# A change to a kernel

A Trainium2 kernel in raw Bass. Each change is traced through the code before it is run; then its result is given, and at the end why.

## The inputs

From the reference program:

~~~python
D_MODEL = 1024
BATCH = 1
SEQ = 256
DEPTH = 2
N_MIXERS = 4
NORM_EPS = 1e-6
Q_BLOCK = 128
ROPE_THETA = 10000.0
FFN_HIDDEN = -(-(8 * D_MODEL // 3) // 256) * 256
HEAD_DIM = 64
NSA_HEADS = D_MODEL // HEAD_DIM
NSA_GROUPS = 4
NSA_CMP_STRIDE = 16
NSA_CMP_LEN = 2 * NSA_CMP_STRIDE
NSA_CMP_HIDDEN = 4 * HEAD_DIM
NSA_SEL_LEN = 64
NSA_N_SEL = 16
NSA_N_LOCAL = 2
NSA_WINDOW = 512
NSA_IN = NSA_HEADS * HEAD_DIM + 6 * NSA_GROUPS * HEAD_DIM + 3 * NSA_HEADS
MLA_HEADS = D_MODEL // 64
MLA_Q_LORA = 3 * D_MODEL // 8
MLA_KV_LORA = D_MODEL // 4
MLA_NOPE = 64
MLA_ROPE = 32
MLA_V = 64
MLA_IN = MLA_Q_LORA + MLA_KV_LORA + MLA_ROPE
RET_HEADS = D_MODEL // 256
RET_QK = 256
RET_V = 2 * RET_QK
RET_CHUNK = 128
RET_IN = 2 * RET_HEADS * RET_QK + 2 * RET_HEADS * RET_V
SSD_INNER = 2 * D_MODEL
SSD_HEADDIM = 64
SSD_HEADS = SSD_INNER // SSD_HEADDIM
SSD_GROUPS = 4
SSD_STATE = 128
SSD_CONV = 4
SSD_CHUNK = 128
SSD_CONV_CH = SSD_INNER + 2 * SSD_GROUPS * SSD_STATE
~~~

The reference program's inputs, by name, type and shape:

~~~text
x: float32 [1, 256, 1024]
c: float32 [1, 1024]
positions: int32 [1, 256]
ada_w: float32 [2, 1024, 6144]
ada_b: float32 [2, 6144]
norm_mix: float32 [2, 1024]
norm_ffn: float32 [2, 1024]
ffn_w_in: float32 [2, 1024, 5632]
ffn_w_out: float32 [2, 2816, 1024]
nsa_w_in: float32 [1, 1024, 2608]
nsa_q_norm: float32 [1, 64]
nsa_k_norm: float32 [1, 3, 64]
nsa_cmp_pe: float32 [1, 2, 32, 64]
nsa_cmp_w1: float32 [1, 2, 2048, 256]
nsa_cmp_w2: float32 [1, 2, 256, 64]
nsa_w_out: float32 [1, 1024, 1024]
mla_w_in: float32 [1, 1024, 672]
mla_q_a_norm: float32 [1, 384]
mla_kv_a_norm: float32 [1, 256]
mla_w_q_b: float32 [1, 384, 1536]
mla_w_kv_b: float32 [1, 256, 2048]
mla_q_norm: float32 [1, 96]
mla_k_norm: float32 [1, 96]
mla_w_out: float32 [1, 1024, 1024]
ret_w_in: float32 [0, 1024, 6144]
ret_gn_w: float32 [0, 2048]
ret_w_out: float32 [0, 2048, 1024]
ssd_w_in: float32 [0, 1024, 5152]
ssd_conv_w: float32 [0, 4, 3072]
ssd_conv_b: float32 [0, 3072]
ssd_dt_bias: float32 [0, 32]
ssd_a_log: float32 [0, 32]
ssd_d: float32 [0, 32]
ssd_norm: float32 [0, 2048]
ssd_w_out: float32 [0, 2048, 1024]
~~~

## The kernel

This version passes the check below. Parts that the changes do not touch are left out, as marked.

~~~python
from contextlib import ExitStack
import numpy as np
import concourse.bass as bass
from concourse import mybir
F32 = mybir.dt.float32
F32R = mybir.dt.float32r
BF16 = mybir.dt.bfloat16
I32 = mybir.dt.int32
ACT = mybir.ActivationFunctionType
ALU = mybir.AluOpType
X = mybir.AxisListType.X
P = 128
S = 256
T = S // P
D = 1024
KD = D // P
# ... lines 17 to 21 left out
DH = 64
G = 4
R = H // G
STRIDE = 16
CLEN = 32
NCMP = S // STRIDE - 1
# ... lines 28 to 32 left out
QL, KVL, ROT, NOPE = 384, 256, 32, 64
DQ = NOPE + ROT
QU = R * DQ
# ... lines 36 to 40 left out
NSEG = 12
RING = 4
DOWN_AHEAD = 3
ARING = 3
HALF = 1024
# ... lines 46 to 52 stand in the diff
QA0 = KVW0 + 4
GATE0 = QA0 + 4
CMPK0 = GATE0 + 2
QB0 = CMPK0 + 4
CMPV0 = QB0 + 4
# ... lines 58 to 62 left out
KVB1 = INB1 + 4
QB1 = KVB1 + 4
OUT1 = QB1 + 8
# ... lines 66 to 72 stand in the diff
U_DOWN0 = U_UP0 + FU
U_IN1 = U_DOWN0 + 2
U_KVB1 = U_IN1 + 2
U_QB1 = U_KVB1 + 4
U_OUT1 = U_QB1 + 4
U_UP1 = U_OUT1 + 2
# ... lines 79 to 88 stand in the diff
T_QA = _batches(2, "dve")
T_SCK = _batches(1, "act")
T_CK = _batches(1, "dve")
T_QB = _batches(2, "act")
T_SCV = _batches(1, "act")
# ... lines 94 to 101 left out
LATENTS = ((3, 2), (0, 2), (2, 1))
# ... lines 103 to 107 left out
T_O1 = _batches(len(PIECES), "st")
T_HF1 = _batches(len(PIECES), "st")
T_HID1 = _batches(FU, "st")
def count_before(owners, n, who):
    return sum(o == who for o in owners[:n])
# ... lines 113 to 119 stand in the diff
    return count_before(TP_EMPTIED, batch, "st")
VEC_GAIN, VEC_LAT, VEC_PE, VEC_NSA, VEC_QK = 0, 32, 37, 69, 73
N_VECS = 75
def trunk(nc, x_in, c_in, positions, ada_w, ada_b, norm_mix, norm_ffn, ffn_w_in, ffn_w_out,
          nsa_w_in, nsa_q_norm, nsa_k_norm, nsa_cmp_pe, nsa_cmp_w1, nsa_cmp_w2, nsa_w_out,
# ... lines 125 to 127 left out
    with ctx:
        def sb(name, shape, dt, stack=ctx):
            return stack.enter_context(nc.sbuf_tensor(name, shape, dt))
        def sem(name):
            return ctx.enter_context(nc.semaphore(name))
        raw = sb("raw", [P, RING, 2 * HALF], F32)
        w_hi = sb("w_hi", [P, RING, HALF], F32R)
        w_lo = sb("w_lo", [P, RING, HALF], F32R)
        ada_ring = sb("ada_ring", [P, ARING, D], F32)
        ada_rows = sb("ada_rows", [P, 3, AQ], F32)
        ada_bias = sb("ada_bias", [P, 2, AQ], F32)
# ... lines 139 to 145 left out
        scratch = sb("scratch", [P, 2 * D], F32)
        tfull = sb("tfull", [P, 2, 512], F32)
        ident = sb("ident", [P, P], F32)
        ident_b = sb("ident_b", [P, P], BF16)
# ... lines 150 to 156 stand in the diff
        ada_cols = sb("ada_cols", [P, NSEG, KD], F32)
        scale_cols = sb("scale_cols", [P, 4, KD], F32)
# ... lines 159 to 175 left out
        lin = [ctx.enter_context(nc.psum_tensor(f"lin{n}", [P, 512], F32)) for n in range(4)]
        tp = [ctx.enter_context(nc.psum_tensor(f"tp{n}", [P, 512], F32)) for n in range(2)]
        sc = [ctx.enter_context(nc.psum_tensor(f"sc{n}", [P, 512], F32)) for n in range(2)]
        score = [sc[0], sc[1], lin[2], lin[3]]
# ... lines 180 to 186 stand in the diff
            kdup_o = sb("kdup_o", [P, 2, T * G * 2 * DH], F32, nsa)
            q_t = sb("q_t", [P, H // 2, S], F32, nsa)
# ... lines 189 to 221 left out
        sq_keys = [q_flat[:, 1024:1536], q_flat[:, 1536:2048]]
# ... lines 223 to 232 left out
        small_in = sem("small_in")
        x_in_done = sem("x_in_done")
        landed = [sem(f"landed{n}") for n in range(RING)]
        hi_ready = sem("hi_ready")
        lo_ready = sem("lo_ready")
        slot_used = sem("slot_used")
        unit_empty_act = sem("unit_empty_act")
# ... lines 240 to 243 left out
        tp_empty_dve = sem("tp_empty_dve")
        tp_empty = {"act": tp_empty_act, "dve": tp_empty_dve}
# ... lines 246 to 257 stand in the diff
        ada_out = sem("ada_out")
        consts = sem("consts")
        inv_ready = sem("inv_ready")
        part_done = sem("part_done")
        scales_ready = sem("scales_ready")
        squares = sem("squares")
        xn_ready = sem("xn_ready")
        cond_landed = sem("cond_landed")
        cond_turned = sem("cond_turned")
        vec_ones = sem("vec_ones")
        vec_landed = sem("vec_landed")
        vec_turned = sem("vec_turned")
        vec_ready = sem("vec_ready")
        cond_ready = sem("cond_ready")
# ... lines 272 to 303 left out
        def split_sizes(s):
# ... lines 305 to 308 left out
            if QB1 <= s < OUT1:
                return (2 if (s - QB1) % 2 == 0 else 1) * QU
            return HALF
# ... lines 312 to 318 stand in the diff
            return slot[:, first:first + n]
# ... lines 320 to 326 stand in the diff
        def rotate(engine, link, temp, v, heads, factors):
            hw = ROT // 2
# ... lines 329 to 341 left out
        def weight_slot(b):
            s = 2 * b
            slot = raw[:, b % RING, :]
            def cut(k, c):
# ... lines 346 to 351 stand in the diff
            for first, c0 in NSA_UNITS.items():
                if first <= s < first + 4:
                    return columns(nsa_w_in[0], 2 * (s - first), 4, c0, 512), cut(4, 512)
# ... lines 355 to 376 left out
        vectors = [(VEC_GAIN + (2 * layer + j) * KD, KD, 0, P, g[layer].rearrange("(k p) -> k p", p=P))
# ... lines 378 to 385 left out
        smalls = [
# ... lines 387 to 389 left out
        smalls += [(w2[:, b], nsa_cmp_w2[0, b].rearrange("(k p) d -> p k d", p=P)) for b in range(2)]
        smalls += [(pos_i[:], positions[0].rearrange("(t p) -> p t", p=P))]
# ... lines 392 to 406 stand in the diff
            def load_up(layer, first, b, i):
                load(b, i)
                j = b - first
                k0 = 4 * (j % 2)
                slot = raw[:, b % RING, :].rearrange("p (k two c) -> p k two c", k=4, two=2)
                for side in range(2):
# ... lines 413 to 419 stand in the diff
                if b == first:
                    for q in range(2):
                        load_up(layer, first, first + q, None)
                    with sp.Fori(0, (FU - 1) // 2) as i:
# ... lines 424 to 427 left out
                src, dst = weight_slot(b)
                load(b)
                sp.dma_start(dst, src).then_inc(landed[b % RING], 16)
                b += 1
            y = out[0].rearrange("(t p) n -> p t n", p=P)
            for n in range(2):
                for t in range(T):
                    sp.wait_ge(resid, 12 + 2 * n + t + 1)
                    sp.dma_start(y[:, t, 512 * n:512 * n + 512],
                                 x[:, t, 512 * n:512 * n + 512]).then_inc(stored, 16)
            sp.wait_ge(stored, 16 * 2 * T)
        def ada_source(a):
            seg, kt = divmod(a, KD)
# ... lines 441 to 443 left out
        def _(pool):
            steps = [0]
            def link(ins):
                steps[0] += 1
                ins.then_inc(pool_step, 1)
                pool.wait_ge(pool_step, steps[0])
# ... lines 450 to 454 left out
            def issue_bias(seg):
                layer, s6 = divmod(seg, 6)
                if seg in POOL_SEGS:
                    pool.dma_start(acc_of(seg)[0:1, :],
                                   ada_b[layer:layer + 1, s6 * D:(s6 + 1) * D]).then_inc(acc_bias, 16)
                    return
                n = rows_by_pe(seg)
                if n >= 2:
                    pool.wait_ge(ada_biased, n - 1)
                for j in range(4):
# ... lines 465 to 488 stand in the diff
                last = nc.gpsimd.affine_select(
# ... lines 490 to 496 stand in the diff
                if a + ARING < NSEG * KD:
                    if a // KD not in POOL_SEGS:
                        pool.wait_ge(ada_used, chunks_by_pe(a + 1))
                    issue(a + ARING)
            def accumulate(seg):
# ... lines 502 to 506 left out
                pool.wait_ge(acc_bias, 16 * (POOL_SEGS.index(seg) + 1))
# ... lines 508 to 539 left out
        def _(act):
# ... lines 541 to 543 left out
            def link(ins):
                steps[0] += 1
                ins.then_inc(act_step, 1)
                act.wait_ge(act_step, steps[0])
# ... lines 548 to 554 left out
            def high_to(n):
                while made[0] < n:
                    high(made[0])
                    made[0] += 1
            def unit_done(s_end):
                act.wait_ge(slot_used, s_end)
            def squares_of_x(k, n, tiles=range(T)):
                for t in tiles:
                    if k == 0:
                        act.wait_ge(x_in_done, 16)
# ... lines 565 to 569 left out
            def scaled_high(batch, k0, nk, scale, shift=None):
                m = stationary_number(batch)
                parity = scaled_count[0] % 2
                scaled_count[0] += 1
                act.wait_ge(tp_filled, batch + 1)
                if m >= 2:
                    act.wait_ge(st_ready, m - 1)
                for k in range(nk):
                    src = tp[batch % 2][:, k * S:(k + 1) * S]
                    dst = tfull[:, parity, k * S:(k + 1) * S]
                    if shift is None:
                        ins = nc.scalar.activation(dst, src, ACT.Copy, scale=scale[:, k:k + 1])
                    else:
                        ins = nc.scalar.activation(dst, src, ACT.Identity, scale=scale[:, k:k + 1],
                                                   bias=shift[:, k:k + 1])
                link(ins)
# ... lines 586 to 592 stand in the diff
            def high_from_tp(batch, dst):
                act.wait_ge(tp_filled, batch + 1)
                nc.scalar.activation(dst, tp[batch % 2][:], ACT.Copy).then_inc(st_high, 1)
            def output_high(batch0):
                for m, (k0, nk) in enumerate(PIECES):
                    act.wait_ge(tp_filled, batch0 + m + 1)
                    nc.scalar.activation(st_hi[:, k0:k0 + nk, :].rearrange("p k s -> p (k s)"),
                                         tp[(batch0 + m) % 2][:, 0:nk * S], ACT.Copy).then_inc(st_high, 1)
            def attention(n_items, item0, tp0, prob_b, prob_tb):
                for n in range(n_items + 2):
                    if n < n_items:
# ... lines 604 to 608 left out
                        for t in range(T):
                            w = (t + 1) * P
                            c0 = t * P
# ... lines 612 to 621 left out
            def feed_forward(up, down, unit0, tp0):
                def unit(u, i=None):
# ... lines 624 to 637 left out
                    act.wait_ge(slot_used, at(i, up + 4 * u + 4, 8))
# ... lines 639 to 646 left out
                unit(FU - 1)
                made[0] = down + 4
# ... lines 649 to 671 stand in the diff
                    if sq is not None:
                        w = sq.shape[1] // T
                        nc.scalar.activation(sq[:, t * w:(t + 1) * w], bank[:, 0:w], ACT.Square)
                    ev = nc.scalar.activation(dst[:, t, c0:c0 + n], bank[:, 0:n], ACT.Copy)
                ev.then_inc(unit_empty_act, 1)
# ... lines 677 to 680 left out
            def compressed_hidden(b, unit, s_end):
                high_to(s_end + 4)
                unit_done(s_end)
                nc.scalar.activation(tfull[:, 0, b * CH:(b + 1) * CH], lin[2 * (unit % 2)][:, 0:CH],
                                     ACT.Silu).then_inc(unit_empty_act, 1)
            def before_norm(s, k, column_halves=False):
                if not column_halves:
                    high_to(s + 2)
                squares_of_x(k, 0)
                squares_of_x(k, 1, [0])
# ... lines 691 to 698 stand in the diff
                act.wait_ge(tp_empty_act, b + 1)
                for odd in range(2):
                    src = kv_t[64 * odd:64 * odd + 64, b, :].rearrange("p (j s) -> p j s", j=2)
                    act.dma_start(z[0:64, b, odd::2, :], src).then_inc(z_done, 16)
                    act.dma_start(z[64:128, b, odd::2, 0:S - 1], src[:, :, 1:S]).then_inc(z_done, 16)
# ... lines 704 to 760 left out
            def latents(u, s_end, parts):
# ... lines 762 to 764 left out
                c0 = (QL, 0)[u]
# ... lines 766 to 773 left out
            def latent_high(m):
                k0, nk = LATENTS[m]
# ... lines 776 to 830 left out
        def _(dve):
# ... lines 832 to 834 left out
            def link(ins):
                steps[0] += 1
                ins.then_inc(dve_step, 1)
                dve.wait_ge(dve_step, steps[0])
# ... lines 839 to 842 left out
            def low_to(n):
                while made[0] < n:
                    low(made[0])
                    made[0] += 1
# ... lines 847 to 866 left out
            def normalise_x():
                counts["squares"] += 2 * T
                dve.wait_ge(squares, counts["squares"])
                link(nc.vector.tensor_tensor(stat[:, 0, 0:T], stat[:, 0, 0:T], stat[:, 0, T:2 * T], ALU.add))
                reciprocal_roots(T, [(T, D)])
                for n in range(2):
                    for t in range(T):
                        ins = nc.vector.tensor_scalar(
                            scratch[:, t * D + 512 * n:t * D + 512 * n + 512], x[:, t, 512 * n:512 * n + 512],
                            stat[:, 3, t:t + 1], None, ALU.mult)
                    ins.then_inc(xn_ready, 1)
            def scaled_low(k0, nk):
                m = counts["scaled"]
                counts["scaled"] += 1
                counts["st"] += 1
                dve.wait_ge(st_high, counts["st"])
                nc.vector.tensor_tensor(
                    st_lo[:, k0:k0 + nk, :], tfull[:, m % 2, 0:nk * S].rearrange("p (k s) -> p k s", k=nk),
                    st_hi[:, k0:k0 + nk, :].bitcast(F32), ALU.subtract).then_inc(st_ready, 1)
            def modulated(s):
                low_to(s + 2)
                for m, (k0, nk) in enumerate(PIECES):
                    scaled_low(k0, nk)
                    if 1 <= m < 3:
                        low_to(s + 2 + m)
            def low_from_tp(batch, hi, lo, i=None):
                counts["st"] += 1
                dve.wait_ge(st_high, at(i, counts["st"], 2))
# ... lines 895 to 904 stand in the diff
            def ada_columns(seg):
                dve.wait_ge(ada_red, ada_at(seg))
                if seg in POOL_SEGS:
                    nc.vector.tensor_copy(ada_cols[:, seg, :], sc[seg % 2][:, 0:KD]).then_inc(ada_out, 1)
                else:
                    nc.vector.tensor_copy(ada_cols[:, seg, :].rearrange("p (j h) -> p j h", h=2),
                                          sc[seg % 2][:, 256:512].rearrange(
                                              "p (h j r) -> p j h r", h=2, r=32)[:, :, :, 0]).then_inc(ada_out, 1)
            def ada_row(seg, row):
                dve.wait_ge(ada_red, ada_at(seg))
                nc.vector.tensor_copy(gate_rows[:, row, 0:512], sc[0][:])
                nc.vector.tensor_copy(gate_rows[:, row, 512:D], sc[1][:]).then_inc(ada_out, 1)
            def modulation(norm, scale_seg):
                dve.wait_ge(ada_out, ada_at(scale_seg))
                link(nc.vector.tensor_scalar(scale_cols[:, norm, :], ada_cols[:, scale_seg, :], 1.0, None,
                                             ALU.add))
                nc.vector.tensor_tensor(scale_cols[:, norm, :], scale_cols[:, norm, :],
                                        gain_cols[:, norm, :], ALU.mult).then_inc(scales_ready, 1)
# ... lines 923 to 962 left out
            def feed_forward(up, down, unit0, tp0, at_start=lambda: None, at_end=lambda: None):
                st0 = counts["st"]
                def unit(u, i=None):
                    for q in range(4):
                        s = up + 4 * u + 4 + q
                        if q == 2 and (u > 0 or i is not None):
                            batch = tp0 + u - 1
                            dve.wait_ge(st_high, at(i, st0 + u, 2))
                            cols = bass.ds(at(i, (u - 1) * 512, 1024), 512)
                            nc.vector.tensor_tensor(hid_lo[:, cols], tp[batch % 2][:],
                                                    hid_hi[:, cols].bitcast(F32),
                                                    ALU.subtract).then_inc(st_ready, 1)
                        low(s, i)
                    for t in range(T):
                        dve.wait_ge(silu_ready, at(i, silu0 + T * u + t + 1, 2 * T))
                        ins = nc.vector.tensor_tensor(hid[:, u % 2, t, :], silu_a[:, u % 2, t, :],
                                                      lin[2 * ((unit0 + u) % 2) + t][:, HU:2 * HU], ALU.mult)
                    ins.then_inc(unit_empty_dve, 1)
# ... lines 981 to 992 left out
                low_to(down + 5)
                counts["st"] = st0 + FU - 1
                low_from_tp(tp0 + FU - 1, hid_hi[:, (FU - 1) * 512:FU * 512], hid_lo[:, (FU - 1) * 512:FU * 512])
# ... lines 996 to 1011 stand in the diff
            def normed_keys(b, c0):
                link(nc.vector.tensor_reduce(stat[:, 0, 0:T * G], sq_keys[b].rearrange(
                    "p (n d) -> p n d", d=DH), X, ALU.add))
                reciprocal_roots(T * G, [(T * G, DH)])
                src = proj[:, :, c0:c0 + G * DH].rearrange("p t (g d) -> p t g d", g=G)
                dst = kdup_o[:, b, :].rearrange("p (t g u d) -> p t g u d", t=T, g=G, u=2)
# ... lines 1018 to 1022 left out
            def blocks(b):
# ... lines 1024 to 1027 left out
                for g in range(G):
                    zg = z[:, b, g, :].rearrange("p (c m u) -> p u m c", u=2, m=CM // 2)
                    for hm in range(2):
                        src = zg[:, 0, :, hm:hm + NCMP]
# ... lines 1032 to 1040 left out
            def scaled_copy(batch, dst, gain):
                dve.wait_ge(tp_filled, batch + 1)
                nc.vector.tensor_scalar(dst, tp[batch % 2][:], gain, None, ALU.mult).then_inc(tp_empty_dve, 1)
            def normed_queries(half_of):
                c0 = half_of * D // 2
                link(nc.vector.tensor_reduce(stat[:, 0, 0:T * 8], sq_queries[half_of].rearrange(
                    "p (n d) -> p n d", d=DH), X, ALU.add))
                reciprocal_roots(T * 8, [(T * 8, DH)])
                src = proj[:, :, c0:c0 + D // 2].rearrange("p t (h d) -> p t h d", d=DH)
# ... lines 1050 to 1057 stand in the diff
            low_to(12)
            dve.wait_ge(unit_empty_act, 2)
            normed_keys(0, 1536)
            low_to(16)
            blocks(0)
            dve.wait_ge(unit_empty_act, 3)
# ... lines 1064 to 1071 left out
            dve.wait_ge(unit_empty_act, U_QA + 1)
# ... lines 1073 to 1294 left out
            for pair in range(2):
# ... lines 1296 to 1306 left out
                for j in range(2):
                    u = 2 * pair + j
                    src = q_tok[:, :, QU * u:QU * u + QU].rearrange("p t (h d) -> p t h d", h=R)
# ... lines 1310 to 1347 left out
        def _(pe):
            xn = [0]
            def three(bank, a_h, a_l, w_h, w_l, first, last):
                nc.tensor.matmul(bank, a_h, w_h, start=first, stop=False)
                nc.tensor.matmul(bank, a_h, w_l, start=False, stop=False)
                return nc.tensor.matmul(bank, a_l, w_h, start=False, stop=last)
# ... lines 1354 to 1365 left out
            def transposes(batch, pieces, rows=P):
                wait_tp(batch)
                for n, src in enumerate(pieces):
                    ins = nc.tensor.transpose(tp[batch % 2][0:rows, n * P:(n + 1) * P], src, ident[:])
                ins.then_inc(tp_filled, 1)
            def last_unit(unit, s0):
                wait_unit(unit)
                for tiles, slots in ((range(T), (0, 1)), ((0,), (2, 3)), ((1,), (2, 3))):
                    for q in slots:
                        s = s0 + q
                        pe.wait_ge(lo_ready, s + 1)
                        for j, k in enumerate(FOUR[q]):
                            for t in tiles:
                                ah, al = stationary(k)[t]
# ... lines 1380 to 1386 left out
            def unit(unit, s0, slots, n, lhs, wait_st=None, chunk_after=()):
# ... lines 1388 to 1390 left out
                for q, kts in enumerate(slots):
                    s = s0 + q
                    pe.wait_ge(lo_ready, s + 1)
# ... lines 1394 to 1402 left out
                    ins.then_inc(slot_used, 1)
                    if q in chunk_after:
                        ada_chunk()
            def stationary(k):
                return [(st_hi[:, k, t * P:(t + 1) * P], st_lo[:, k, t * P:(t + 1) * P]) for t in range(T)]
            FOUR = [[0, 1], [2, 3], [4, 5], [6, 7]]
            def next_tokens():
# ... lines 1410 to 1416 stand in the diff
                                        for k in range(k0, k0 + nk) for t in range(T)])
            def o_batch(o):
                def batch(batch0, m):
                    k0, nk = PIECES[m]
# ... lines 1421 to 1423 left out
            def st_wait(batch0, batch):
                def wait(k):
                    for m, (k0, nk) in enumerate(PIECES):
                        if k == k0:
                            pe.wait_ge(st_ready, stationary_number(batch0) + m + 1)
                            if m + 2 < len(PIECES):
                                batch(batch0, m + 2)
                return wait
            def rows_product(seg, kt, chunk):
                for j in range(4):
                    ins = nc.tensor.matmul(sc[seg % 2][32 * j:32 * j + 32, 0:AQ], cond_b[:, kt, :],
                                           chunk[:, AQ * j:AQ * j + AQ], start=(kt == 0), stop=(kt == KD - 1))
                return ins
            next_chunk = [EARLY * KD]
            def ada_chunk():
                a = next_chunk[0]
                seg, kt = divmod(a, KD)
                n = a - EARLY * KD
                if kt == 0:
                    pe.wait_ge(ada_biased, rows_by_pe(seg - 1))
                    if seg == 9:
                        pe.wait_ge(ada_out, ada_at(8))
                pe.wait_ge(ada_landed[n % ARING], 16 * (n // ARING + 1))
                rows_product(seg, kt, ada_ring[:, n % ARING, :]).then_inc(ada_used, 1)
                next_chunk[0] += 1
                while next_chunk[0] // KD in POOL_SEGS:
                    next_chunk[0] += KD
            def ada_turned(seg):
                pe.wait_ge(ada_biased, rows_by_pe(seg + 1))
                for h in range(2):
                    ins = nc.tensor.transpose(sc[seg % 2][:, 256 + h * P:256 + (h + 1) * P],
                                              ada_rows[:, seg % 3, h * P:(h + 1) * P], ident[:])
                ins.then_inc(ada_red, 1)
# ... lines 1457 to 1516 left out
            def feed_forward(up, down, unit0, tp0, tp_h, at_start=lambda: None, at_end=lambda: None,
# ... lines 1518 to 1555 left out
                def down_product(k, ns, tiles=range(T)):
                    for t in tiles:
                        c0 = k * S + t * P
# ... lines 1559 to 1565 left out
                for k in range(DOWN_AHEAD):
                    pe.wait_ge(lo_ready, down + k + 1)
                    pe.wait_ge(st_ready, hid0 + k // 2 + 1)
                    down_product(k, [0])
                wait_unit(unit0 + FU + 1)
                for k in range(FK - RING):
                    if k < DOWN_AHEAD:
                        down_product(k, [1]).then_inc(slot_used, 1)
                    else:
                        pe.wait_ge(lo_ready, down + k + 1)
                        pe.wait_ge(st_ready, hid0 + k // 2 + 1)
                        down_product(k, range(2)).then_inc(slot_used, 1)
# ... lines 1578 to 1581 left out
                for k in range(FK - RING, FK):
                    pe.wait_ge(lo_ready, down + k + 1)
                    pe.wait_ge(st_ready, hid0 + k // 2 + 1)
                    ins = down_product(k, [0])
                ins.then_inc(part_done, 1)
                for k in range(FK - RING, FK):
                    ins = down_product(k, [1], [0])
# ... lines 1589 to 1628 stand in the diff
                    transposes(T_K + 2 * b + m, [kdup_o[:, b, t * 512 + g * P:t * 512 + (g + 1) * P]
                                                 for g in (2 * m, 2 * m + 1) for t in range(T)])
            def transposed_queries(part, batch0):
# ... lines 1632 to 1635 left out
            def transposed_hidden(b, batch):
                pe.wait_ge(unit_empty_act, (U_CMPK, U_CMPV)[b] + 1)
                transposes(batch, [tfull[:, 0, (2 * b + j) * P:(2 * b + j + 1) * P] for j in range(2)])
            def compressed(b, batch, hidden_batch):
# ... lines 1640 to 1642 left out
                    ins = nc.tensor.matmul(tp[batch % 2][:, 0:DH], sc_t[:, (2 * b + k) * P:(2 * b + k + 1) * P],
                                           w2[:, b, k, :], start=(k == 0), stop=(k == 1))
# ... lines 1645 to 1650 stand in the diff
                q, j = divmod(k, 4)
                s = GATE0 + q
                if j == 0:
                    pe.wait_ge(lo_ready, s + 1)
# ... lines 1655 to 1659 left out
                if j == 3:
                    ins.then_inc(slot_used, 1)
            compress(0, U_CMPK, CMPK0, None, EACH)
            wait_tp(T_G)
            pe.wait_ge(unit_empty_act, U_GATE + 1)
# ... lines 1665 to 1668 left out
            unit(U_QB, QB0, FOUR, 512, stationary, None, EACH)
            transposed_queries(0, T_QA)
            def keys_of_hidden(k):
                if k == 8:
# ... lines 1673 to 1679 stand in the diff
            next_tokens()
            transposes(T_KC, [scratch[:, 2 * DH:4 * DH]])
# ... lines 1682 to 1698 left out
            def compressed_values(n):
                if n == 2:
# ... lines 1701 to 1703 left out
                    for j in range(8):
                        t, pair, u = j // 4, j // 2 % 2, j % 2
# ... lines 1706 to 1724 left out
            def nsa_v(n, t):
                g, b, h = item_head(n)
                c0 = 1792 + 512 * b + g * DH
# ... lines 1728 to 1746 left out
            def latent_transposes(m):
                k0, nk = LATENTS[m]
# ... lines 1749 to 1819 left out
~~~

## The check

Each version is built for the chip and then run in the instruction-level simulator with its race detector on. The run must end, and the outputs must be finite and agree with the reference within bounds. A version can fail by a data race, a semaphore race, a deadlock, NaN or inf, wrong values, a read of memory that it has not written, or a refusal by the build. The simulator fills memory that was never written with NaN and refuses most reads of bytes that still belong to an earlier tile. The race detector takes semaphore waits and drains, with what follows from them, as order. Queue order serves between TensorE's matmuls and transposes, except in the row-tile case below; on another engine it does not order a compute instruction's write after an earlier compute instruction's read, whatever the distance. It also counts as data races, when nothing orders them, two engines on one PSUM bank and 32-partition quadrant, reads included; two matmuls from different row tiles of one tiling mode into one bank and quadrant; and two Pool instructions in which different Q7 cores both read or both write the same 16 partitions, the cores being counted from each operand's start partition. A wait on an engine's compute instruction covers its earlier compute instructions. Most reads of SBUF or PSUM bytes last written under another tensor's name are refused, padding included.

## Change 1, to the kernel above

~~~diff
--- before.py
+++ after.py
@@ -46,7 +46,8 @@
 AQ = D // 4
 EARLY = 2
 POOL_SEGS = (5, 6, 7, 8, 11)
-ADA_ORDER = (0, 1, 3, 4, 2, 5, 6, 7, 8, 9, 10, 11)
+ADA_ORDER = (3, 4, 2, 5, 6, 7, 8, 9, 10, 11)
+BLOCKS = D // AQ
 KVC0 = 0
 KVS0 = KVC0 + 4
 KVW0 = KVS0 + 4
@@ -66,7 +67,7 @@
 UP1 = OUT1 + 8
 DOWN1 = UP1 + 4 * FU
 END = DOWN1 + FK
-NSA_UNITS = {KVC0: 1024, KVS0: 1536, KVW0: 2048, QA0: 0, QB0: 512}
+NSA_UNITS = {KVW0: 2048, QA0: 0, QB0: 512}
 UNIT_EMPTIED = ["act"] * 8 + ["dve"] * (2 + FU + 2) + ["act"] * 10 + ["dve"] * (2 + FU + 2)
 U_KVC, U_KVS, U_KVW, U_QA, U_GATE, U_CMPK, U_QB, U_CMPV = range(8)
 U_OUT0, U_UP0 = 8, 10
@@ -79,10 +80,11 @@
 U_DOWN1 = U_UP1 + FU
 TP_EMPTIED = []
 PIECES = ((0, 1), (1, 1), (2, 2), (4, 2), (6, 2))
+FIRST_PIECES = ((0, 2), (2, 2), (4, 2), (6, 2))
 def _batches(n, *who):
     TP_EMPTIED.extend(who[i % len(who)] for i in range(n))
     return len(TP_EMPTIED) - n
-T_H0 = _batches(len(PIECES), "st")
+T_H0 = _batches(len(FIRST_PIECES), "st")
 T_KVC = _batches(2, "act")
 T_K = _batches(4, "act")
 T_G = _batches(1, "act")
@@ -113,7 +115,7 @@
 def ada_at(seg):
     return ADA_ORDER.index(seg) + 1
 def rows_by_pe(seg):
-    return sum(s not in POOL_SEGS for s in range(seg))
+    return sum(s not in POOL_SEGS for s in range(EARLY, seg))
 def chunks_by_pe(a):
     return sum(n // KD not in POOL_SEGS for n in range(EARLY * KD, a))
 def stationary_number(batch):
@@ -150,7 +152,9 @@
         ones = sb("ones", [P, P], F32)
         tri = sb("tri", [P, P], BF16)
         cmp_mask = sb("cmp_mask", [P, T, H // 2 * CP], BF16)
-        cond_rows = sb("cond_rows", [KD, P], F32)
+        first_rows = sb("first_rows", [4 * KD, P], F32)
+        first_cols = sb("first_cols", [P, 3 * KD], F32)
+        group_heads = sb("group_heads", [P, 1], F32)
         cond_b = sb("cond_b", [P, KD, 32], F32)
         vec_rows = sb("vec_rows", [P, P], F32)
         vec_cols = sb("vec_cols", [P, N_VECS], F32)
@@ -180,7 +184,7 @@
         CMP_BANKS = [lin[2], lin[3], lin[0], lin[1]]
         first_mods = ExitStack()
         with first_mods:
-            ada_first = sb("ada_first", [P, KD, 2 * D], F32, first_mods)
+            ada_first = sb("ada_first", [P, BLOCKS, 2, KD, AQ], F32, first_mods)
         nsa = ExitStack()
         with nsa:
             proj = sb("proj", [P, T, QKV], F32, nsa)
@@ -246,12 +250,16 @@
         st_high = sem("st_high")
         st_ready = sem("st_ready")
         ada_landed = [sem(f"ada_landed{n}") for n in range(ARING)]
-        first_landed = [sem(f"first_landed{n}") for n in range(KD)]
+        first_landed = [sem(f"first_landed{n}") for n in range(2 * BLOCKS)]
+        first_summed = sem("first_summed")
+        first_rowed = sem("first_rowed")
+        first_turned = sem("first_turned")
+        first_scaled = sem("first_scaled")
+        ident_ready = sem("ident_ready")
         bias_zero = sem("bias_zero")
         bias_landed = [sem(f"bias_landed{n}") for n in range(2)]
         acc_bias = sem("acc_bias")
         ada_used = sem("ada_used")
-        ada_summed = sem("ada_summed")
         ada_biased = sem("ada_biased")
         acc_pool = sem("acc_pool")
         ada_red = sem("ada_red")
@@ -312,7 +320,7 @@
         def raw_part(s):
             n = split_sizes(s)
             slot = raw[:, (s // 2) % RING, :]
-            if KVB1 <= s < QB1:
+            if s < KVW0 or KVB1 <= s < QB1:
                 v = slot.rearrange("p (k c) -> p k c", k=2)
                 return v[:, :, (s % 2) * 512:(s % 2 + 1) * 512]
             first = 0 if s % 2 == 0 else (split_sizes(s - 1))
@@ -320,7 +328,7 @@
         def part_of(buf, s):
             n = split_sizes(s)
             v = buf[:, s % RING, 0:n]
-            if KVB1 <= s < QB1:
+            if s < KVW0 or KVB1 <= s < QB1:
                 return v.rearrange("p (k c) -> p k c", k=2)
             return v
         q_factors = [cs_q[:, n] for n in range(4)]
@@ -346,6 +354,8 @@
                 return slot[:, 0:k * c].rearrange("p (k c) -> p k c", k=k)
             def columns(w, k0, k, c0, c):
                 return w.rearrange("(k p) n -> p k n", p=P)[:, k0:k0 + k, c0:c0 + c]
+            if s < KVW0:
+                return columns(nsa_w_in[0], s, 2, 1024, D), cut(2, D)
             for which, first in ((0, CMPK0), (1, CMPV0)):
                 if first <= s < first + 4:
                     return columns(nsa_cmp_w1[0, which], 4 * (s - first), 8, 0, CH), cut(8, CH)
@@ -392,15 +402,18 @@
         N_SMALL = 16 * len(smalls)
         @block.sync
         def _(sp):
-            sp.dma_start(cond_rows[:], c_in[0].rearrange("(k p) -> k p", p=P)).then_inc(cond_landed, 16)
-            for a in range(KD):
-                pair, seg = divmod(a, 2)
-                src = ada_w[0].rearrange("(k p) n -> p k n", p=P)[:, 2 * pair:2 * pair + 2,
-                                                                  seg * D:(seg + 1) * D]
-                sp.dma_start(ada_first[:, a, :].rearrange("p (k n) -> p k n", k=2),
-                             src).then_inc(first_landed[a], 16)
-                if a == 3:
-                    sp.dma_start(x[:], x_in[0].rearrange("(t p) n -> p t n", p=P)).then_inc(x_in_done, 16)
+            firsts = (c_in[0], norm_mix[0], ada_b[0, 0:D], ada_b[0, D:2 * D])
+            for n, src in enumerate(firsts):
+                sp.dma_start(first_rows[n * KD:(n + 1) * KD, :],
+                             src.rearrange("(k p) -> k p", p=P)).then_inc(cond_landed, 16)
+            sp.dma_start(x[:], x_in[0].rearrange("(t p) n -> p t n", p=P)).then_inc(x_in_done, 16)
+            for j in range(BLOCKS):
+                for seg in (1, 0):
+                    c0 = seg * D + AQ * j
+                    sp.dma_start(ada_first[:, j, seg], ada_w[0].rearrange("(k p) n -> p k n", p=P)[
+                        :, :, c0:c0 + AQ]).then_inc(first_landed[2 * j + seg], 16)
+                src, dst = weight_slot(j)
+                sp.dma_start(dst, src).then_inc(landed[j], 16)
             def load(b, i=None):
                 if b >= RING or i is not None:
                     sp.wait_ge(lo_ready, at(i, 2 * (b - RING) + 2, 8))
@@ -413,7 +426,7 @@
                     c0 = at(i, HU * (j // 2), 2 * HU)
                     src = up_view[layer][:, k0:k0 + 4, side, bass.ds(c0, HU)]
                     sp.dma_start(slot[:, :, side, :], src).then_inc(landed[b % RING], 16)
-            b = 0
+            b = BLOCKS
             while b < END // 2:
                 layer = 0 if b < UP1 // 2 else 1
                 first = (UP0, UP1)[layer] // 2
@@ -465,24 +478,21 @@
                     c0 = s6 * D + AQ * j
                     pool.dma_start(ada_bias[32 * j:32 * j + 1, n % 2, :],
                                    ada_b[layer:layer + 1, c0:c0 + AQ]).then_inc(bias_landed[n % 2], 16)
-            ins = nc.gpsimd.memset(ada_bias[:], 0.0)
-            ins.then_inc(bias_zero, 1)
-            pool.wait_ge(bias_zero, 1)
-            for seg in range(EARLY):
-                issue_bias(seg)
+            link(nc.gpsimd.memset(ident[:], 0.0))
+            nc.gpsimd.affine_select(out=ident[:], in_=ident[:], compare_op=ALU.not_equal, fill=1.0, base=0,
+                                    pattern=[[-1, P]], channel_multiplier=1).then_inc(ident_ready, 1)
+            nc.gpsimd.memset(ada_bias[:], 0.0).then_inc(bias_zero, 1)
             for n in range(ROT // 2):
                 f = float(np.float32(np.float64(10000.0) ** (-2.0 * n / ROT)))
                 ins = nc.gpsimd.memset(inv[:, n:n + 1], f)
             ins.then_inc(inv_ready, 1)
             nc.gpsimd.memset(ones[:], 1.0)
-            nc.gpsimd.memset(ident[:], 0.0)
             nc.gpsimd.memset(ident_b[:], 0.0)
             nc.gpsimd.memset(tri[:], 0.0)
             nc.gpsimd.memset(v_cmp[:], 0.0)
             link(nc.gpsimd.memset(cmp_mask[:], 0.0))
-            for t in (ident, ident_b):
-                nc.gpsimd.affine_select(out=t[:], in_=t[:], compare_op=ALU.not_equal, fill=1.0, base=0,
-                                        pattern=[[-1, P]], channel_multiplier=1)
+            nc.gpsimd.affine_select(out=ident_b[:], in_=ident_b[:], compare_op=ALU.not_equal, fill=1.0, base=0,
+                                    pattern=[[-1, P]], channel_multiplier=1)
             nc.gpsimd.affine_select(out=tri[:], in_=tri[:], compare_op=ALU.is_ge, fill=MASKED,
                                     base=0, pattern=[[-1, P]], channel_multiplier=1)
             for t in range(T):
@@ -490,7 +500,14 @@
                     out=cmp_mask[:, t, :], in_=cmp_mask[:, t, :], compare_op=ALU.is_ge, fill=MASKED,
                     base=t * P - CLEN + 1, pattern=[[0, H // 2], [-STRIDE, CP]], channel_multiplier=1)
             last.then_inc(consts, 1)
-            pool.wait_ge(first_landed[KD - 3], 16)
+            pool.wait_ge(vec_ones, 1)
+            for r0, nr, c0, nc_, src in vectors:
+                pool.dma_start(vec_rows[r0:r0 + nr, c0:c0 + nc_], src).then_inc(vec_landed, 16)
+            with nc.allow_non_contiguous_dma(reason="vectors laid out over partitions"):
+                for dst, src in smalls:
+                    pool.dma_start(dst, src).then_inc(small_in, 16)
+            pool.wait_ge(bias_zero, 1)
+            pool.wait_ge(first_landed[2 * BLOCKS - 4], 16)
             for a in range(EARLY * KD, EARLY * KD + ARING):
                 issue(a)
             def issue_next(a):
@@ -586,7 +603,7 @@
                 nc.scalar.activation(st_hi[:, k0:k0 + nk, :], tfull[:, parity, 0:nk * S].rearrange(
                     "p (k s) -> p k s", k=nk), ACT.Copy).then_inc(st_high, 1)
             def modulated(norm, batch0, shift_seg):
-                act.wait_ge(scales_ready, norm + 1)
+                act.wait_ge(scales_ready, norm)
                 for m, (k0, nk) in enumerate(PIECES):
                     scaled_high(batch0 + m, k0, nk, scale_cols[:, norm, k0:k0 + nk],
                                 ada_cols[:, shift_seg, k0:k0 + nk])
@@ -649,23 +666,17 @@
                 high_to(down + 5)
                 high_from_tp(tp0 + FU - 1, hid_hi[:, (FU - 1) * 512:FU * 512])
                 high_to(down + FK)
-            act.wait_ge(vec_ones, 1)
-            for r0, nr, c0, nc_, src in vectors[:4]:
-                act.dma_start(vec_rows[r0:r0 + nr, c0:c0 + nc_], src).then_inc(vec_landed, 16)
             act.wait_ge(cond_turned, 1)
             nc.scalar.activation(cond_b[:], lin[2][:, 0:KD].unsqueeze(2).broadcast_to([P, KD, 32]),
                                  ACT.Silu).then_inc(cond_ready, 1)
-            for r0, nr, c0, nc_, src in vectors[4:]:
-                act.dma_start(vec_rows[r0:r0 + nr, c0:c0 + nc_], src).then_inc(vec_landed, 16)
             squares_of_x(0, 0)
             squares_of_x(0, 1)
-            with nc.allow_non_contiguous_dma(reason="vectors laid out over partitions"):
-                for dst, src in smalls:
-                    act.dma_start(dst, src).then_inc(small_in, 16)
-            high_to(4)
-            modulated(0, T_H0, 0)
-            def empty_unit(unit, s_end, dst, c0, n, sq=None):
-                high_to(s_end + 4)
+            for m, (k0, nk) in enumerate(FIRST_PIECES):
+                high_to(2 * m + 2)
+                act.wait_ge(first_scaled, m + 1)
+                scaled_high(T_H0 + m, k0, nk, scale_cols[:, 0, k0:k0 + nk], ada_cols[:, 0, k0:k0 + nk])
+            def empty_unit(unit, s_end, dst, c0, n, sq=None, ahead=4):
+                high_to(s_end + ahead)
                 unit_done(s_end)
                 for t in range(T):
                     bank = lin[2 * (unit % 2) + t]
@@ -691,8 +702,8 @@
                 high_to(s + 2)
                 squares_of_x(k, 1, [1])
                 high_to(s + 4)
-            empty_unit(U_KVC, KVC0 + 4, proj, 1024, 512)
-            empty_unit(U_KVS, KVS0 + 4, proj, 1536, 512, sq_keys[0])
+            empty_unit(U_KVC, KVW0 - 1, proj, 1024, 512)
+            empty_unit(U_KVS, KVW0, proj, 1536, 512, sq_keys[0], 3)
             for b in range(2):
                 act.wait_ge(tp_filled, T_KVC + b + 1)
                 nc.scalar.activation(kv_t[:, b, :], tp[(T_KVC + b) % 2][:], ACT.Copy).then_inc(tp_empty_act, 1)
@@ -895,10 +906,7 @@
                 nc.vector.tensor_tensor(lo, tp[batch % 2][:], hi.bitcast(F32), ALU.subtract).then_inc(st_ready, 1)
             def ada_biases(seg):
                 n = rows_by_pe(seg)
-                if seg < EARLY:
-                    dve.wait_ge(ada_summed, seg + 1)
-                else:
-                    dve.wait_ge(ada_used, chunks_by_pe((seg + 1) * KD))
+                dve.wait_ge(ada_used, chunks_by_pe((seg + 1) * KD))
                 dve.wait_ge(bias_landed[n % 2], 64 * (n // 2 + 1))
                 nc.vector.tensor_tensor(ada_rows[:, seg % 3, :], sc[seg % 2][:, 0:AQ], ada_bias[:, n % 2, :],
                                         ALU.add).then_inc(ada_biased, 1)
@@ -996,16 +1004,39 @@
             nc.vector.memset(vec_rows[:], 1.0).then_inc(vec_ones, 1)
             nc.vector.memset(kc_t[64:128, 0], 0.0)
             nc.vector.memset(kc_t[0:64, 1], 0.0)
+            dve.wait_ge(cond_ready, 1)
+            link(nc.vector.tensor_copy(first_cols[:], lin[2][:, KD:4 * KD]))
+            shift_bias, scale_bias = first_cols[:, KD:2 * KD], first_cols[:, 2 * KD:3 * KD]
+            nc.vector.tensor_scalar(scale_bias, scale_bias, 1.0, None, ALU.add)
+            dve.wait_ge(ident_ready, 1)
+            link(nc.vector.tensor_reduce(group_heads[:], ident[:].rearrange("p (g r) -> p g r", r=32)[:, :, 0],
+                                         X, ALU.add))
+            def block_rows(j):
+                dve.wait_ge(first_summed, j + 1)
+                if j > 0:
+                    dve.wait_ge(first_turned, j)
+                nc.vector.tensor_copy(ada_rows[:, 0, :], sc[0][:, 0:AQ])
+                nc.vector.tensor_copy(ada_rows[:, 1, :], sc[1][:, 0:AQ]).then_inc(first_rowed, 1)
+            def block_columns(j):
+                dve.wait_ge(first_turned, j + 1)
+                k = slice(2 * j, 2 * j + 2)
+                nc.vector.tensor_tensor(ada_cols[:, 0, k], sc[0][:, AQ:AQ + 2], shift_bias[:, k], ALU.add)
+                link(nc.vector.tensor_tensor(scale_cols[:, 0, k], sc[1][:, AQ:AQ + 2], scale_bias[:, k], ALU.add))
+                nc.vector.tensor_tensor(scale_cols[:, 0, k], scale_cols[:, 0, k], first_cols[:, k],
+                                        ALU.mult).then_inc(first_scaled, 1)
+            normalise_x()
+            block_rows(0)
+            block_columns(0)
+            for m, (k0, nk) in enumerate(FIRST_PIECES):
+                low_to(2 * m + 1)
+                scaled_low(k0, nk)
+                low_to(2 * m + 2)
+                if m + 1 < BLOCKS:
+                    block_rows(m + 1)
+                    block_columns(m + 1)
             dve.wait_ge(vec_turned, 1)
-            nc.vector.tensor_copy(vec_cols[:], lin[3][:, 0:N_VECS]).then_inc(vec_ready, 1)
-            normalise_x()
-            ada_biases(0)
-            ada_biases(1)
-            ada_columns(0)
-            ada_columns(1)
+            nc.vector.tensor_copy(vec_cols[:], sc[0][:, AQ + 2:AQ + 2 + N_VECS]).then_inc(vec_ready, 1)
             dve.wait_ge(vec_ready, 1)
-            modulation(0, 1)
-            modulated(0)
             nc.vector.tensor_scalar(nsa_gains[:, 0:1], nsa_gains[:, 0:1], float(DH ** -0.5), None,
                                     ALU.mult).then_inc(scale_in_gain, 1)
             dve.wait_ge(scale_in_gain, 1)
@@ -1050,8 +1081,7 @@
                 nc.vector.tensor_tensor(src, src, stat[:, 3, 0:T * 8].rearrange(
                     "p (t h) -> p t h", t=T).unsqueeze(3).broadcast_to([P, T, 8, DH]),
                     ALU.mult).then_inc(xn_ready, 1)
-            low_to(8)
-            dve.wait_ge(ada_summed, EARLY)
+            dve.wait_ge(first_summed, BLOCKS)
             nc.vector.memset(k_even[64:128], 0.0)
             nc.vector.memset(k_odd[0:64], 0.0)
             link(nc.vector.memset(scratch[:], 0.0))
@@ -1410,7 +1440,7 @@
                 xn[0] += 1
                 pe.wait_ge(xn_ready, xn[0])
             def x_batch(batch0, m):
-                k0, nk = PIECES[m]
+                k0, nk = (FIRST_PIECES if batch0 == T_H0 else PIECES)[m]
                 if k0 in (0, KD // 2):
                     next_tokens()
                 transposes(batch0 + m, [scratch[:, t * D + k * P:t * D + (k + 1) * P]
@@ -1589,40 +1619,69 @@
                 ins.then_inc(part_done, 1)
                 for k in range(FK - RING, FK):
                     down_product(k, [1], [1]).then_inc(slot_used, 1)
-            pe.wait_ge(consts, 1)
-            pe.wait_ge(cond_landed, 16)
-            nc.tensor.transpose(lin[2][:, 0:KD], cond_rows[:], ident[0:KD, 0:KD]).then_inc(cond_turned, 1)
-            pe.wait_ge(vec_landed, 16 * len(vectors))
-            nc.tensor.transpose(lin[3][:, 0:P], vec_rows[:], ident[:]).then_inc(vec_turned, 1)
+            pe.wait_ge(ident_ready, 1)
+            pe.wait_ge(cond_landed, 16 * 4)
+            nc.tensor.transpose(lin[2][:, 0:4 * KD], first_rows[:], ident[0:4 * KD, 0:4 * KD]).then_inc(cond_turned, 1)
             pe.wait_ge(cond_ready, 1)
-            def first_mods_product(a):
-                pair, seg = divmod(a, 2)
-                pe.wait_ge(first_landed[a], 16)
-                for part in range(2):
-                    ins = rows_product(seg, 2 * pair + part, ada_first[:, a, part * D:(part + 1) * D])
-                if pair == KD // 2 - 1:
-                    ins.then_inc(ada_summed, 1)
-            for a in range(6):
-                first_mods_product(a)
+            def block_product(j):
+                if j > 0:
+                    pe.wait_ge(first_scaled, j)
+                for seg in (1, 0):
+                    pe.wait_ge(first_landed[2 * j + seg], 16)
+                    for kt in range(KD):
+                        g = 32 * (kt % 4)
+                        ins = nc.tensor.matmul(sc[seg][g:g + 32, 0:AQ], cond_b[:, kt, :],
+                                               ada_first[:, j, seg, kt, :], start=(kt < 4), stop=(kt >= 4))
+                ins.then_inc(first_summed, 1)
+            def block_turned(j):
+                pe.wait_ge(first_rowed, j + 1)
+                for seg in (1, 0):
+                    for h in range(2):
+                        ins = nc.tensor.matmul(sc[seg][:, AQ + h:AQ + h + 1], ada_rows[:, seg, h * P:(h + 1) * P],
+                                               group_heads[:], start=True, stop=True)
+                ins.then_inc(first_turned, 1)
+            def first_slot(q, unit, kts):
+                s = 2 * q + unit
+                pe.wait_ge(lo_ready, s + 1)
+                for j in kts:
+                    k = 2 * q + j
+                    for t, (ah, al) in enumerate(stationary(k)):
+                        ins = three(lin[2 * unit + t][:], ah, al, w_hi[:, s % RING, 512 * j:512 * j + 512],
+                                    w_lo[:, s % RING, 512 * j:512 * j + 512], k == 0, k == KD - 1)
+                return ins
+            block_product(0)
             x_batch(T_H0, 0)
             x_batch(T_H0, 1)
-            for a in range(6, KD):
-                first_mods_product(a)
-            ada_turned(0)
-            ada_turned(1)
+            block_turned(0)
+            for q in range(BLOCKS):
+                pe.wait_ge(st_ready, stationary_number(T_H0) + q + 1)
+                if q + 2 < BLOCKS:
+                    x_batch(T_H0, q + 2)
+                first_slot(q, 0, (0, 1)).then_inc(slot_used, 1)
+                if q + 1 < BLOCKS:
+                    block_product(q + 1)
+                    first_slot(q, 1, (0,))
+                    block_turned(q + 1)
+                else:
+                    pe.wait_ge(first_scaled, BLOCKS)
+                    pe.wait_ge(vec_landed, 16 * len(vectors))
+                    nc.tensor.transpose(sc[0][:, AQ + 2:AQ + 2 + P], vec_rows[:], ident[:]).then_inc(vec_turned, 1)
+                    first_slot(q, 1, (0,))
+                first_slot(q, 1, (1,)).then_inc(slot_used, 1)
             KT16 = [[0, 1, 2, 3], [4, 5, 6, 7], [8, 9, 10, 11], [12, 13, 14, 15]]
             def compress(b, u, s0, among=None, chunk_after=()):
                 pe.wait_ge(a_ready, b + 1)
                 unit(u, s0, KT16, CH, lambda k: [(a_hi[:, k, :], a_lo[:, k, :])], among, chunk_after)
             EACH = range(4)
-            unit(U_KVC, KVC0, FOUR, 512, stationary, st_wait(T_H0, x_batch), (2, 3))
-            unit(U_KVS, KVS0, FOUR, 512, stationary, None, EACH)
-            pe.wait_ge(unit_empty_act, 1)
-            for b in range(2):
-                c0 = 1024 + 256 * b
-                transposes(T_KVC + b, [proj[:, t, c0 + P * j:c0 + P * (j + 1)]
-                                       for j in range(2) for t in range(T)])
-            unit(U_KVW, KVW0, FOUR, 512, stationary, None, EACH)
+            def latent_keys(k):
+                if k == 2:
+                    for b in range(2):
+                        c0 = 1024 + 256 * b
+                        transposes(T_KVC + b, [proj[:, t, c0 + P * j:c0 + P * (j + 1)]
+                                               for j in range(2) for t in range(T)])
+            unit(U_KVW, KVW0, FOUR, 512, stationary, latent_keys, EACH)
+            ada_chunk()
+            ada_chunk()
             def transposed_keys(b):
                 next_tokens()
                 for m in range(2):
@@ -1645,6 +1704,8 @@
                 ins.then_inc(tp_filled, 1)
             transposed_keys(0)
             unit(U_QA, QA0, FOUR, 512, stationary, None, EACH)
+            ada_chunk()
+            ada_chunk()
             transposed_keys(1)
             wait_unit(U_GATE)
             for k in range(KD):
@@ -1673,7 +1734,7 @@
                     transposed_hidden(0, T_SCK)
                 elif k == 12:
                     compressed(0, T_CK, T_SCK)
-            compress(1, U_CMPV, CMPV0, keys_of_hidden, (0, 1))
+            compress(1, U_CMPV, CMPV0, keys_of_hidden, EACH)
             transposed_queries(1, T_QB)
             ada_turned(3)
             transposed_hidden(1, T_SCV)
~~~

### Trace

1. Hunks in order.
- Constants: `ADA_ORDER` loses segments 0 and 1; `BLOCKS` = 4; `NSA_UNITS` loses KVC0 and KVS0; `FIRST_PIECES` has four pairs, so `T_H0` has 4 tp batches; `rows_by_pe` counts from `EARLY`.
- Buffers: `first_rows`, `first_cols`, `group_heads` added, `cond_rows` removed; `ada_first` reshaped. Semaphores `first_summed/rowed/turned/scaled` and `ident_ready` added, `ada_summed` removed.
- Slots 0 to 7: `raw_part`, `part_of`, `weight_slot` use two k rows, of 1024 columns in `weight_slot`.
- SP: four row loads, x, then blocks with their weights; `b` starts at 4.
- Pool: ident first, bias issue removed, vector and small DMAs moved here.
- ACT: `scales_ready` threshold drops by one, first modulation per block, `empty_unit` gains `ahead`.
- DVE: `block_rows`, `block_columns`, `vec_cols` read from sc[0].
- PE: `pe.wait_ge(consts, 1)` removed; block products on sc[0] and sc[1], `first_slot` on lin[0..3]; chunks and T_KVC transposes moved.

2. Sizes. `ada_first` is 4*2*8*256 = 16384 floats per partition, as before (8*2048). The small buffers grow by about 100 bytes, so no sum is needed.

3. Weights. For b = j, s = 2j, `columns(nsa_w_in[0], s, 2, 1024, D)` takes k rows 2j and 2j+1 and columns 1024 to 2047. `part_of` takes half s%2, so even s is KVC and odd s is KVS. `first_slot(q, unit, ...)` reads s = 2q+unit at 512*j, into lin[0..1] or lin[2..3]. k = 0 starts and k = 7 stops. These indices agree.

4. Column sums. Quadrant g gets kt = g/32 with start and kt = g/32+4 with stop. The Trainium skill's PSUM page gives `first_mm` a zero region of bank by written quadrants, so the other quadrants keep their sums. All contractions span 128 partitions, so there are column tiles but no differing row tiles. `group_heads` is 1 at partitions 0, 32, 64 and 96; its matmul adds the four partials into column 256+h.

5. Biases and gain. lin[2] holds c, gain, shift bias and scale bias in columns 0-7, 8-15, 16-23 and 24-31. `first_cols` copies 8 to 31, so gain is 0:8, shift 8:16 and scale 16:24, as `block_columns` reads them. The copy follows `cond_ready`, so ACT and DVE do not read the bank together. PE first writes lin[2] again after `block_product(1)`, which waits `first_scaled` 1, later on DVE than the copy.

6. Does sc collide? j=0: product, `first_summed` 1, DVE copies, `first_rowed` 1, `block_turned(0)`, `first_turned` 1, DVE columns, `first_scaled` 1, product 1. A middle j=2 waits `first_scaled` 2 and DVE waits `first_turned` 2 before rewriting `ada_rows`. After j=3 PE waits `first_scaled` 4 and transposes into sc[0][:, 258:386]. Every handover on sc has a wait.

7. Could `ada_chunk` for segment 2 meet the `vec_cols` read of sc[0]? Its `ada_biased` threshold is now 0. It follows slot 8, for which PE waits `lo_ready` 9. DVE reaches `low(8)` only in `low_to(12)`, after the vec copy and its `vec_ready` wait. That closes it.

8. Deadlock in the first loop. ACT m=2 needs `high(5)`, hence by the ring slot_used 2. PE gives that after `block_turned(1)`, which needs `first_rowed` 2, which DVE gives in m=0. st_ready 1, 2, 3 and 4 serve q = 0 to 3. `x_batch(2)` and `(3)` need batches 0 and 1 emptied, which st_ready 1 and 2 show. No cycle appears.

9. KVC unit. `unit_done(7)` is the increment of `first_slot(3, 0, ...)`, the seventh. `block_product(3)` precedes it on PE, so writes to `proj`, which may overlay `ada_first`, are ordered. DVE's memsets of `scratch` and `k_even` wait `first_summed` 4, after `x_batch(3)` at q=1 and all products. `latent_keys` needs unit 0 emptied; `unit(U_KVW)` reuses lin[0] and its opening lines are left out, but the bank reuse needs that same wait.

10. Chunk totals. Before: 2+4+4+4+4+4+2 = 24. After: 6+6+4+4+4 = 24, all before `ada_turned(3)`. Segment 2 ends in QA slot 1 instead of KVW slot 1; DVE has passed `low_to(16)` before its hidden lines, so QA can run. The places of `ada_biases(3)` and `(4)` are left out. Bias numbering gives segments 2, 3, 4 the values 0, 1, 2 and fits `bias_landed`.

11. Removed wait. Pool runs `link(nc.gpsimd.memset(cmp_mask[:], 0.0))`, then affine_selects on ident_b, tri and cmp_mask, of which `last.then_inc(consts, 1)` alone signals. Before, PE's first act was `pe.wait_ge(consts, 1)`, and ACT and DVE inherited it through `cond_turned`. Now PE waits `ident_ready`, which comes before those selects. Who else orders them?

12. Candidates. `inv_ready` precedes them. `vec_landed` is a DMA completion; Pool waits only `vec_ones` between the selects and that DMA, never `consts`. The memsets are covered by the link, the selects are not. Nor does `bias_zero` help, being earlier. The kernel itself waits `bias_zero` before DMAs into the memset buffer, treating a Pool DMA as not ordered behind Pool compute. The GPSIMD page of the Trainium skill says that consecutive Pool instructions are no barrier between the cores, and that completion gates only what waits on the semaphore.

13. Later Pool waits. `ada_landed` for segments 2 to 4 is also only DMA completion. `accumulate` for segment 5 has links and would cover the selects, but its result goes to sc banks, which attention uses as `score`, so it likely comes after the first mask use. The lines that read tri, ident_b and cmp_mask are left out, as is any second `consts` wait; none is printed.

14. Weighing. The block pipeline, its banks and its counts close. The open fault is the loss of the only printed wait on `consts`: layer 0's masks and bf16 identity would be read with no order after Pool's affine_selects. The forecast is a data race on those tiles, with a hidden `consts` wait as the main way to a pass and the moved chunk positions as a smaller deadlock risk.

Verdict before the run: it fails with a data race (chance of passing: 45 in 100).

### Result

The version failed with a data race.

~~~text
RaceCondition: Single-core race (core 0)
READ(cmp_mask) without proper synchronization with prior op WRITE(cmp_mask) which is Pool instruction #32, but this READ is only synchronized with Pool instructions through #29.
Prior Instruction I-354 :  PL TensorScalarAffineSelect out=[dt.bfloat16@cmp_mask_set:[[512, 128], [1, 256]]] in=[R[Pool_val_-246811958_355], dt.bfloat16@cmp_mask_set:[[512, 128], [1, 256]]] base=-31 pattern=[[0, 8], [-16, 32]] channel_multiplier=1 compare_op=AluOpType.is_ge fill_value=nan 
Current Instruction I-4247 :  PE Matmult wait:S[tp_empty_dve]>=4 out=[dt.float32@lin0_set:[[512, 128], [1, 512]]] in=[dt.bfloat16@cmp_mask_set:[[512, 128], [0, 2], [1, 256]], dt.bfloat16@ident_b_set:[[128, 128], [1, 128]]] start_tensor_calc=True stop_tensor_calc=False tile_size=(128, 128) tile_position=(0, 0) 
~~~

## Trying a fix

Steps 11 and 12 found this. Pool #29 fits `link(nc.gpsimd.memset(cmp_mask[:], 0.0))`; three selects later, #32 (`base=-31`) is the `t = 0` cmp_mask select that PE's matmul reads unordered. PE needs `consts` before the masks; placing its wait ahead of `vec_turned` also serves DVE.

~~~diff
--- before.py
+++ after.py
@@ -1665,4 +1665,5 @@
                 else:
                     pe.wait_ge(first_scaled, BLOCKS)
+                    pe.wait_ge(consts, 1)
                     pe.wait_ge(vec_landed, 16 * len(vectors))
                     nc.tensor.transpose(sc[0][:, AQ + 2:AQ + 2 + P], vec_rows[:], ident[:]).then_inc(vec_turned, 1)
~~~

`last.then_inc(consts, 1)` covers all the earlier Pool selects, so tri, ident_b and both cmp_mask slices are ordered before every later PE read, and DVE inherits that through `vec_turned`. Pool reaches `consts` without waiting on another engine, so no cycle arises, and the first block products still start on `ident_ready`. The remaining risk is a second fault hidden behind this race, such as the moved chunks or a left-out reader. Chance of passing: 84 in 100.

The patched version passed the check.

The pass confirms that the missing `consts` wait was the fault, and no second race or deadlock showed; the patched version was not run on a chip. The patch cures it and keeps the early start on `ident_ready`. PE's added wait stands beside its `vec_landed` wait, and Pool issues those DMAs after the selects in program order.

## Why change 1 failed

The deciding rule, from the Trainium skill's architecture page, is that engines synchronise only through semaphores. Before the change PE's opening `pe.wait_ge(consts, 1)` protected all the mask and identity reads; `ident_ready` is signalled before those selects. The read comes much later in the program, so visible damage on a chip is unclear (not run).

The trace in hindsight. The forecast was right, and by the right cause. Steps 11 and 12 decided it, and what they rest on holds: the removed `consts` wait, the selects left outside the link, and the finding that neither `inv_ready`, `bias_zero` nor `vec_landed` covers them. Step 11 misnames one signal: in the printed lines before the change, `cond_turned` carried the order to ACT, but DVE waited for `vec_turned`, a later PE instruction, and so it inherited the order all the same. Step 3 misnames a helper: it is `raw_part` that takes half s%2, while `part_of` only views buffer slot `s % RING` as two k rows; its conclusion, even s for KVC and odd s for KVS, stands. Recounted, the chunk totals of 24 before and after, the seventh `slot_used`, and the slice 258:386 all hold.

Step 13 rested on left-out lines and a guess about when `accumulate` first counts; the message settles that nothing had covered the select by that read, a hidden `consts` wait included. The deadlock risk from moved chunks, named in step 14, did not appear; the patched version keeps those positions.

To carry over. When a start-up wait is narrowed to an earlier signal so that an engine can begin sooner, list every buffer the old semaphore covered and find, for each, a wait that still stands before its first read or write by another engine.
